# A change to a kernel

A Trainium2 kernel in raw Bass. Each change is traced through the code before it is run; then its result is given, and at the end why.

## The inputs

From the reference program:

~~~python
D_MODEL = 1024
BATCH = 1
SEQ = 256
DEPTH = 2
HEAD_DIM = 64
ROPE_THETA = 10000.0
NORM_EPS = 1e-6
A_HEADS = 8
IDX_HEADS = 4
IDX_DIM = 64
IDX_TOPK_MAX = 256
B_HEADS = 8
B_KV_HEADS = 2
WINDOW = 128
C_HEADS = 8
MOBA_BLOCK = 256
MOBA_TOPK = 3
C_Q_CHUNK = 64
Q_BLOCK = 128
N_BRANCH = 3
BRANCH_WIDTH = 8 * HEAD_DIM
D_FF = 4 * D_MODEL
IN_SIZES = (
    A_HEADS * HEAD_DIM, HEAD_DIM, HEAD_DIM,
    IDX_HEADS * IDX_DIM, IDX_DIM, IDX_HEADS,
    B_HEADS * HEAD_DIM, B_KV_HEADS * HEAD_DIM, B_KV_HEADS * HEAD_DIM,
    C_HEADS * HEAD_DIM, C_HEADS * HEAD_DIM, C_HEADS * HEAD_DIM,
    N_BRANCH * D_MODEL,
)
N_IN = sum(IN_SIZES)
kernel_name = 'hybrid_dsa_swa_moba_gated_block'
_drawn_inputs = setup_inputs
def setup_inputs(seed: int = 0) -> dict:
    key = jax.random.key(seed)
    ks = jax.random.split(key, 10)
    f32 = jnp.float32
    x = jax.random.normal(ks[0], (BATCH, SEQ, D_MODEL), f32)
    norm1 = 1.0 + 0.01 * jax.random.normal(ks[1], (DEPTH, D_MODEL), f32)
    w_in = jax.random.normal(ks[2], (DEPTH, D_MODEL, N_IN), f32) * D_MODEL ** -0.5
    sinks = 0.5 * jax.random.normal(ks[3], (DEPTH, B_HEADS), f32)
    w_branch = jax.random.normal(ks[4], (DEPTH, N_BRANCH, BRANCH_WIDTH, D_MODEL), f32) * BRANCH_WIDTH ** -0.5
    w_out = jax.random.normal(ks[5], (DEPTH, D_MODEL, D_MODEL), f32) * D_MODEL ** -0.5
    norm2 = 1.0 + 0.01 * jax.random.normal(ks[6], (DEPTH, D_MODEL), f32)
    w_ff1 = jax.random.normal(ks[7], (DEPTH, D_MODEL, D_FF), f32) * D_MODEL ** -0.5
    w_ff2 = jax.random.normal(ks[8], (DEPTH, D_FF, D_MODEL), f32) * D_FF ** -0.5
    norm_f = 1.0 + 0.01 * jax.random.normal(ks[9], (D_MODEL,), f32)
    return {'x': x, 'norm1': norm1, 'w_in': w_in, 'sinks': sinks, 'w_branch': w_branch,
            'w_out': w_out, 'norm2': norm2, 'w_ff1': w_ff1, 'w_ff2': w_ff2, 'norm_f': norm_f}
def setup_inputs(seed=0):
    import zlib
    import numpy as np
    out = dict(_drawn_inputs(seed))
    spreads = {}
    factors = {'norm1': 3.817, 'sinks': 6.477, 'norm2': 4.346, 'norm_f': 5.637}
    for name, (base, spread) in spreads.items():
        noise = np.random.default_rng([zlib.crc32(name.encode()), seed]).standard_normal(out[name].shape)
        drawn = base * np.exp(spread * noise) if base else spread * noise
        out[name] = __import__('jax').numpy.asarray(drawn.astype(out[name].dtype))
    for name, factor in factors.items():
        out[name] = (out[name] * factor).astype(out[name].dtype)
    return out
~~~

## The kernel

This version passes the check below. Parts that the changes do not touch are left out, as marked.

~~~python
from contextlib import ExitStack
import concourse.bass as bass
from concourse import mybir
F32 = mybir.dt.float32
F32R = mybir.dt.float32r
BF16 = mybir.dt.bfloat16
ALU = mybir.AluOpType
ACT = mybir.ActivationFunctionType
AX = mybir.AxisListType
P = 128
SEQ = 256
MT = SEQ // P
D = 1024
KT = D // P
HD = 64
DFF = 4096
LAYERS = 2
EPS = 1e-6
QKV = 3268
GATES = 3 * D
N_IN = QKV + GATES
CW = 512
KU = 4
SHORT = QKV % CW
CHUNKS = 1 + N_IN // CW
QKV_CHUNKS = 1 + QKV // CW
RING = 4
RAW = 2
FFC = DFF // CW
K_STRAIGHT = 10
K_GATES = 2 * QKV_CHUNKS
# ... lines 32 to 41 stand in the diff
C_Q, C_K, C_V = 1732, 2244, 2756
SCALE = HD ** -0.5
IDX_SCALE = (64 ** -0.5) * (4 ** -0.5)
TOPK = SEQ // 4
ROUNDS = TOPK // 8
TAKEN = -3.0e38
MASKED = -1.0e30
# ... lines 49 to 52 left out
BRANCH_INDEX = {"a": 0, "b": 1, "c": 2}
# ... lines 54 to 78 left out
def program(nc, x, norm1, w_in, sinks, w_branch, w_out, norm2, w_ff1, w_ff2, norm_f, rope, masks,
            identity, out):
    win_v = w_in.rearrange("l (k p) n -> p (l k) n", p=P)
    wbr_v = w_branch.rearrange("l b (k p) n -> p (l b k) n", p=P)
    wout_v = w_out.rearrange("l (k p) n -> p (l k) n", p=P)
    wup_v = w_ff1.rearrange("l (k p) n -> p (l k) n", p=P)
    wdown_v = w_ff2.rearrange("l (k p) n -> p (l k) n", p=P)
    x_v = x.rearrange("b (m p) d -> p (b m) d", p=P)
    out_v = out.rearrange("b (m p) d -> p (b m) d", p=P)
    with ExitStack() as ctx:
        def sb(name, shape, dt=F32):
            return ctx.enter_context(nc.sbuf_tensor(name, shape, dt))
        def sem(name):
            return ctx.enter_context(nc.semaphore(name))
        bank = [ctx.enter_context(nc.psum_tensor(f"bank{i}", [P, 512], F32)) for i in range(8)]
        raw = sb("raw", [P, RAW, KU, CW])
        w_hi = sb("w_hi", [P, RING, KU, CW], F32R)
        w_lo = sb("w_lo", [P, RING, KU, CW], F32R)
        xs = sb("xs", [P, MT, D])
        h_hi = sb("h_hi", [P, KT, SEQ], F32R)
# ... lines 99 to 106 stand in the diff
        gate_flat = gate[:, :, :].rearrange("p m n -> p (m n)")
        rt1 = gate_flat[:, 0:1280]
        rt2 = gate_flat[:, 1280:2560]
        relu_dots = gate_flat[:, 2560:2560 + 4 * 384].rearrange("p (h n) -> p h n", h=4)
        score = gate_flat[:, 5632:6016]
        picked = gate_flat[:, 5120:5504]
        up_relu = gate_flat[:, 0:1024].rearrange("p (m n) -> p m n", m=MT)
# ... lines 114 to 119 stand in the diff
        k_pair = sb("k_pair", [P, 4, MT, P])
        prob = sb("prob", [P, 2, 768])
        part = prob[:, :, :].rearrange("p a n -> p (a n)")[:, 0:1024].rearrange("p (m n) -> p m n", m=MT)
        prob_t = sb("prob_t", [P, 768])
        o_sb = sb("o_sb", [P, 2, 2, P])
        rope_sb = sb("rope_sb", [P, MT, 2, HD])
        causal_f = sb("causal_f", [P, 384])
        mask_b = sb("mask_b", [P, 3, 384], BF16)
        table_out = sb("table_out", [P, 1])
        causal_bias = sb("causal_bias", [P, 384])
        ident = sb("ident", [P, P])
        ident_neg = sb("ident_neg", [P, P], BF16)
        zeros = sb("zeros", [P, CW], BF16)
        top8 = sb("top8", [P, 2, 8])
# ... lines 134 to 141 stand in the diff
        row_max = sb("row_max", [P, 2, 4])
        neg_max = sb("neg_max", [P, 2, 4])
        row_sum = sb("row_sum", [P, 2, 4])
        sink_arg = sb("sink_arg", [P, 2, 4])
        sink_exp = sb("sink_exp", [P, 2, 4])
        row_inv = sb("row_inv", [P, 2, 4])
        raw_in = [sem(f"raw_in{i}") for i in range(RAW)]
        x_in = [sem(f"x_in{c}") for c in range(2)]
        ident_in, const_in, small_in, out_sent, gf_in = (sem(n) for n in (
            "ident_in", "const_in", "small_in", "out_sent", "gf_in"))
        hi_ready = sem("hi_ready")
        lo_ready = sem("lo_ready")
        mm_done = sem("mm_done")
        x_ready = sem("x_ready")
        const_ready = sem("const_ready")
        consts_set = sem("consts_set")
# ... lines 158 to 160 left out
        half_lo = sem("half_lo")
        ssq_ready = sem("ssq_ready")
        rstd_ready = sem("rstd_ready")
# ... lines 164 to 181 left out
        relu_ready = sem("relu_ready")
        sq_ready = sem("sq_ready")
        act_t = sem("act_t")
        act_t_hi = sem("act_t_hi")
# ... lines 186 to 192 stand in the diff
            return l * (2 * CHUNKS) + (n + 1)
        def unit_no(l, k, it=None):
            n = l * UNITS + k
            return n if it is None else n + it * RING
        def half_no(l, k, m, it=None):
            n = l * (2 * UNITS) + (2 * k + m + 1 + 2 * RING)
            return n if it is None else n + it * (2 * RING)
        class Count:
            def __init__(self, per_layer):
                self.per_layer, self.n = per_layer, 0
            def one_more(self):
                self.n += 1
# ... lines 205 to 226 stand in the diff
                        col = i * (2 * CW) + (SHORT + (j // 2) * CW)
                        load(l, 2 + j, win_v[:, bass.ds(l * KT + (j % 2) * KU, KU), bass.ds(col, CW)], it=i)
                for r in range(6):
                    c, b = r // 3, BRANCH_INDEX[BRANCHES[r % 3]]
                    load(l, K_BRANCH + r, wbr_v[:, bass.ds(l * 12 + b * KU, KU), c * CW:(c + 1) * CW])
                for r in range(4):
                    load(l, K_OUT + r, wout_v[:, bass.ds(l * KT + (r // 2) * KU, KU),
                                              (r % 2) * CW:(r % 2 + 1) * CW])
                for r in range(2):
# ... lines 236 to 255 stand in the diff
            act.dma_start(ident[:, :], identity).then_inc(ident_in, 16)
# ... lines 257 to 264 stand in the diff
                    n = n + it * (RING // RAW)
                act.wait_ge(raw_in[k % RAW], n * 16)
                act.wait_ge(mm_done, half_no(l, k - RING, 1, it))
                act.activation(w_hi[:, k % RING, :, 0:width], raw[:, k % RAW, :, 0:width],
                               ACT.Copy).then_inc(hi_ready, 1)
            def half_high(l, group, c, gains):
                for b in range(2):
                    act.wait_ge(half_t, l * 12 + (4 * group + 2 * c + b + 1))
                    src = bank[(6, 4)[c] + b]
                    kt = 4 * c + 2 * b
                    if gains is None:
                        act.activation(h_hi[:, kt:kt + 2, :], src[:, :].rearrange("p (a n) -> p a n", a=2),
                                       ACT.Copy, scale=0.5).then_inc(half_hi, 1)
                    else:
                        act.activation(h_hi[:, kt, :], src[:, 0:SEQ], ACT.Identity, bias=0.0,
                                       scale=gain[:, gains, kt:kt + 1])
# ... lines 281 to 290 stand in the diff
                if e < QKV_CHUNKS:
                    if e == 0:
                        dst, src = proj[:, m, 0:SHORT], src[:, 0:SHORT]
                    else:
                        lo = SHORT + (e - 1) * CW
                        dst = proj[:, m, lo:lo + CW]
                        src = src[:, :]
                    act.activation(dst, src, ACT.Identity, bias=0.0,
                                   scale=rstd[:, m:m + 1]).then_inc(proj_ready, 1)
                else:
                    g = e - QKV_CHUNKS
                    act.activation(gate[:, m, g * CW:(g + 1) * CW], src[:, :], ACT.Tanh, bias=0.0,
                                   scale=rstd_half[:, m:m + 1]).then_inc(proj_ready, 1)
            def take_t(l, kind, step):
# ... lines 305 to 311 left out
                else:
                    b, p = STEPS[step]
                    act.activation(br_hi[:, 4 * BRANCH_INDEX[b] + p, :], src, ACT.Copy).then_inc(t_taken, 1)
            def exponentials(l, s):
# ... lines 316 to 323 left out
                for n in range(4):
                    lo, w = (0, 256) if n < 2 else (256, 128)
                    act.activation(prob[:, par, 384 * (n % 2) + lo:384 * (n % 2) + lo + w],
                                   bank[2 + n % 2][:, lo:lo + w], ACT.Exp, bias=neg_max[:, par, n:n + 1],
                                   scale=SCALE, accum_out=row_sum[:, par, n:n + 1]).then_inc(exp_done, 1)
                if STEPS[s][0] == "b":
                    act.wait_ge(sink_arg_ready, l * 4 + (s - 2) + 1)
                    act.activation(sink_exp[:, par, :], sink_arg[:, par, :], ACT.Exp).then_inc(sink_exp_ready, 1)
# ... lines 332 to 347 stand in the diff
            with act.Fori(0, LAYERS) as l:
                high(l, 0, width=SHORT)
                act.wait_ge(small_in, l * 48 + 48)
                half_high(l, 0, 0, 0)
                high(l, 1, width=SHORT)
                half_high(l, 0, 1, 0)
                high(l, 2)
                sum_squares(l, 0)
                high(l, 3)
                act.wait_ge(rstd_ready, l * 2 + 1)
                for m in range(MT):
                    take_proj(l, 0, 1, m)
                with act.Fori(0, 2) as i:
                    for j in range(2):
                        high(l, 4 + 2 * j, it=i)
                        high(l, 5 + 2 * j, it=i)
                        for m in range(MT):
                            act.wait_ge(mm_done, half_no(l, 3 + 2 * j, m, i))
                            act.activation(proj[:, m, bass.ds(i * (2 * CW) + (SHORT + j * CW), CW)],
                                           bank[2 * (1 - j) + m][:, :], ACT.Identity, bias=0.0,
                                           scale=rstd[:, m:m + 1]).then_inc(proj_ready, 1)
                for u in range(K_OUT - K_STRAIGHT):
# ... lines 370 to 377 left out
                    last = k < K_BRANCH and k % 2 == 1
# ... lines 379 to 394 left out
                high(l, K_OUT + 2)
                high(l, K_OUT + 3)
                half_high(l, 1, 1, None)
                high(l, K_OUT + 4)
                high(l, K_OUT + 5)
# ... lines 400 to 418 stand in the diff
            for c in range(2):
                dve.wait_ge(x_in[c], 16)
                dve.sem_inc(x_ready, 2)
            def low(l, k, it=None, width=CW):
                dve.wait_ge(hi_ready, unit_no(l, k, it) + 1)
                dve.tensor_tensor(w_lo[:, k % RING, :, 0:width], raw[:, k % RAW, :, 0:width],
                                  w_hi[:, k % RING, :, 0:width].bitcast(F32),
                                  ALU.subtract).then_inc(lo_ready, 1)
            def half_low(l, group, c, gains):
                for b in range(2):
                    dve.wait_ge(half_hi, l * 12 + (4 * group + 2 * c + b + 1))
                    src = bank[(6, 4)[c] + b]
                    kt = 4 * c + 2 * b
                    if gains is None:
                        dve.scalar_tensor_tensor(
                            h_lo[:, kt:kt + 2, :], src[:, :].rearrange("p (a n) -> p a n", a=2), 0.5,
                            h_hi[:, kt:kt + 2, :].bitcast(F32), ALU.mult, ALU.subtract).then_inc(half_lo, 1)
                        continue
                    for a in range(2):
                        ins = dve.scalar_tensor_tensor(
# ... lines 439 to 445 stand in the diff
                    dve.tensor_tensor(cols, cols, bank[banks + m][:, :], ALU.add).then_inc(x_ready, 1)
            def maxima(l, own, s):
                par, b = s % 2, STEPS[s][0]
                dve.wait_ge(s_done, l * 2 * NS + 2 * s + 2)
# ... lines 450 to 453 left out
                dve.wait_ge(dve_step, own.value(l))
                if b != "b":
                    dve.tensor_scalar(neg_max[:, par, :], row_max[:, par, :], -SCALE, None,
                                      ALU.mult).then_inc(neg_ready, 1)
# ... lines 458 to 460 left out
                dve.scalar_tensor_tensor(
                    neg_max[:, par, :].rearrange("p (m h) -> p m h", m=2),
                    row_max[:, par, :].rearrange("p (m h) -> p m h", m=2), -SCALE, sk,
                    ALU.mult, ALU.min).then_inc(neg_ready, 1)
# ... lines 465 to 471 left out
            def inverse_sums(l, own, s):
                par = s % 2
                dve.wait_ge(exp_done, l * 4 * NS + 4 * s + 4)
                if STEPS[s][0] == "b":
                    dve.wait_ge(sink_exp_ready, l * 4 + (s - 2) + 1)
                    dve.tensor_tensor(row_sum[:, par, :], row_sum[:, par, :], sink_exp[:, par, :],
                                      ALU.add).then_inc(dve_step, own.one_more())
                    dve.wait_ge(dve_step, own.value(l))
                dve.reciprocal(row_inv[:, par, :], row_sum[:, par, :]).then_inc(dve_step, own.one_more())
                return own.n
            def normalise(l, own, s, n):
                par = s % 2
                dve.wait_ge(pv_done, l * NO + (s - 2) + 1)
                dve.wait_ge(dve_step, own.value(l, n))
                dve.tensor_tensor(
                    o_sb[:, par, :, :].rearrange("p m (h d) -> p (m h) d", h=2),
                    bank[7][:, 0:256].rearrange("p (a d) -> p a d", a=4),
                    row_inv[:, par, :].unsqueeze(2).to_broadcast([P, 4, HD]), ALU.mult).then_inc(o_ready, 1)
            def out_low(l, s):
# ... lines 491 to 493 left out
                kt = 4 * BRANCH_INDEX[b] + p
                dve.tensor_tensor(br_lo[:, kt, :], bank[6][:, 0:SEQ], br_hi[:, kt, :].bitcast(F32),
                                  ALU.subtract).then_inc(ot_lo, 1)
            def index_scores(l, own, s):
                dve.wait_ge(exp_done, l * 4 * NS + 4 * s + 4)
                for j in range(2):
                    h = 2 * s + j
                    for m, lo, w in ((1, 0, 256), (0, 256, 128)):
                        cols = score[:, lo:lo + w]
                        wt = proj[:, m, I_W + h:I_W + h + 1]
                        if h == 0:
                            dve.tensor_scalar(cols, relu_dots[:, h, lo:lo + w], wt, None,
                                              ALU.mult).then_inc(dve_step, own.one_more())
                        else:
                            dve.wait_ge(dve_step, own.value(l, own.n - 1))
                            dve.scalar_tensor_tensor(cols, relu_dots[:, h, lo:lo + w], wt, cols, ALU.mult,
                                                     ALU.add).then_inc(dve_step, own.one_more())
            def settled(l, own):
                dve.wait_ge(dve_step, own.value(l))
# ... lines 513 to 522 left out
            with dve.Fori(0, LAYERS) as l:
# ... lines 524 to 530 left out
                dve.tensor_scalar(sink_neg[:, :], sink_raw[:, :], -1.0, None,
                                  ALU.mult).then_inc(dve_step, own.one_more())
                low(l, 3)
                with dve.Fori(0, 2) as i:
                    for j in range(RING):
                        low(l, 4 + j, it=i)
                inverse = {}
                for u in range(K_OUT - K_STRAIGHT):
                    k = K_STRAIGHT + u
                    if 3 <= u <= NS:
                        maxima(l, own, u - 1)
                    low(l, k + 2)
# ... lines 543 to 549 stand in the diff
                        dve.wait_ge(dve_step, own.value(l))
                        dve.sem_inc(chosen, 1)
                    if 4 <= u <= NS + 1:
# ... lines 553 to 556 left out
                    if u == FIRST_A:
                        dve.wait_ge(dve_step, own.value(l))
                        dve.scalar_tensor_tensor(mask_b[:, 2, :], picked[:, :], TAKEN, causal_f[:, :],
                                                 ALU.is_gt, ALU.add).then_inc(chosen, 1)
# ... lines 561 to 564 left out
                    if k >= K_BRANCH:
                        r = k - K_BRANCH
                        c, b = r // 3, BRANCH_INDEX[BRANCHES[r % 3]]
                        for m in range(MT):
# ... lines 569 to 575 left out
                            dve.scalar_tensor_tensor(dst, gate[:, m, b * D + c * CW:b * D + (c + 1) * CW], 1.0,
                                                     bank[2 * (r % 2) + m][:, :], ALU.add,
                                                     ALU.mult).then_inc(part_ready, 1)
                    if k == K_BRANCH + 4:
                        half_low(l, 1, 0, None)
                assert own.n == DVE_PER_LAYER, (own.n, DVE_PER_LAYER)
                low(l, K_OUT + 2)
                low(l, K_OUT + 3)
                half_low(l, 1, 1, None)
                low(l, K_OUT + 4)
                add_to_x(l, 0, K_OUT + 2, 0)
                low(l, K_OUT + 5)
# ... lines 588 to 633 stand in the diff
                inverse_rms(l * 2 + 1, lambda n: l * POOL_PER_LAYER + n)
                for n, (col, heads, chunks, shared) in enumerate(sections):
                    if n:
# ... lines 637 to 639 left out
                    t1 = rt1[:, 0:2 * heads * HD].rearrange("p (m h d) -> p m h d", m=MT, d=HD)
# ... lines 641 to 647 left out
                    pool.tensor_tensor(t2[:, :, :, half:HD], v[:, :, :, 0:half],
                                       sn[:, :, :, half:HD].to_broadcast([P, MT, heads, half]),
                                       ALU.mult).then_inc(pool_step, 1)
                    pool.wait_ge(pool_step, l * POOL_PER_LAYER + (3 + n + 1))
# ... lines 652 to 656 left out
                    pool.tensor_tensor(v, t1, t2, ALU.add).then_inc(rope_done, 1)
                for r in range(6):
# ... lines 659 to 661 left out
                    for m in range(MT):
# ... lines 663 to 665 left out
                        cols = merged[:, m, c * CW:(c + 1) * CW]
                        pool.tensor_tensor(cols, cols, part[:, m, :], ALU.add).then_inc(part_added, 1)
                inverse_rms(l * 2 + 2, lambda n: l * POOL_PER_LAYER + (8 + n))
                def square(chunk, first=False):
                    for m in range(MT):
                        pool.wait_ge(relu_ready, l * 2 * FFC + chunk * 2 + m + 1)
                        if not first:
                            pool.wait_ge(act_t, l * 2 * FFC + chunk * 2)
# ... lines 674 to 694 stand in the diff
                                pauses[n // 4]()
                            n += 1
                            ins = pe.matmul(bank[banks + m][:, 0:width], a[:, kt, rows],
                                            w[:, slot, kt, 0:width],
                                            start=first and kt == 0 and p == 0,
                                            stop=last and kt == KU - 1 and p == 2)
                    ins.then_inc(mm_done, 1)
            def rows_of(t, n):
                return t[:, KU * n:KU * (n + 1), :]
            def transpose_half(l, group, c, src):
                for b in range(2):
                    for a in range(2):
                        for m in range(MT):
                            kt = 4 * c + 2 * b + a
# ... lines 709 to 736 left out
            def scores(l, s):
# ... lines 738 to 742 left out
                    pe.wait_ge(exp_done, l * 4 * NS + 4 * s)
                if s == FIRST_A:
                    pe.wait_ge(chosen, l * 2 + 2)
# ... lines 746 to 752 stand in the diff
                for m, keys, lo in ((1, 256, 0), (0, 128, 256)):
                    for j in range(2):
                        rows = slice(HD * j, HD * j + HD)
# ... lines 756 to 787 left out
            with pe.Fori(0, LAYERS) as l:
                pe.wait_ge(x_ready, l * 8 + 2)
                transpose_half(l, 0, 0, xs)
                for r in range(2):
                    pauses = {}
                    if r == 0:
                        def x_half():
# ... lines 795 to 803 stand in the diff
                        def free(m, j=j):
                            if j == 0:
                                pe.wait_ge(proj_ready, proj_no(l, 0) + i * 4)
                            if j == 2:
                                pe.wait_ge(proj_ready, proj_no(l, m + 1) + i * 4)
                        unit(l, 2 + j, rows_of(h_hi, j % 2), rows_of(h_lo, j % 2), banks, j % 2 == 0, j % 2 == 1,
                             it=i, free=free)
                for u in range(K_OUT - K_STRAIGHT):
                    k = K_STRAIGHT + u
                    pauses = {}
# ... lines 814 to 824 left out
                    if k < K_BRANCH:
                        e, r = k // 2, k % 2
                        def free(m):
                            if r == 0:
                                pe.wait_ge(proj_ready, proj_no(l, 2 * (e - 1) + m + 1))
# ... lines 830 to 840 left out
                    def free(m):
                        if r >= 2:
                            pe.wait_ge(part_ready, l * 12 + 2 * (r - 2) + m + 1)
                    if r == 4:
                        def merged_half():
                            pe.wait_ge(part_added, l * 8 + 4)
                            transpose_half(l, 1, 0, merged)
                        pauses[3] = merged_half
                    unit(l, k, rows_of(br_hi, b), rows_of(br_lo, b), 2 * (r % 2), True, True, free=free,
# ... lines 850 to 864 stand in the diff
                            transpose_half(l, 2, 0, xs)
                        pauses[2] = x_half
# ... lines 867 to 892 stand in the diff
                                kt = 2 * b + a
# ... lines 894 to 914 stand in the diff
    angle = np.arange(SEQ, dtype=np.float32)[:, None] * inv.astype(np.float32)[None, :]
    c, s = np.cos(angle), np.sin(angle)
# ... lines 917 to 923 stand in the diff
    for at, m, keys in ((0, 1, 256), (256, 0, 128)):
# ... lines 925 to 931 stand in the diff
    from concourse.bass_utils import run_bass_kernel_spmd
    def features_on_rows(a):
        return a.reshape(LAYERS, KT, P).transpose(2, 0, 1).reshape(P, LAYERS * KT)
# ... lines 935 to 945 left out
~~~

## The check

Each version is built for the chip and then run in the instruction-level simulator with its race detector on. The run must end, and the outputs must be finite and agree with the reference within bounds. A version can fail by a data race, a semaphore race, a deadlock, NaN or inf, wrong values, a read of memory that it has not written, or a refusal by the build. The simulator fills memory that was never written with NaN and refuses most reads of bytes that still belong to an earlier tile.

## Change 1, to the kernel above

~~~diff
--- before.py
+++ after.py
@@ -32,10 +32,12 @@
 K_BRANCH = K_GATES + 2 * (GATES // CW)
 K_OUT = K_BRANCH + 6
 K_UP0 = K_OUT + 4
-K_LOOP = K_UP0 + 2
-K_DOWN7 = K_LOOP + 4 * (FFC - 1)
+K_UP1 = K_UP0 + 2
+K_LOOP = K_UP1 + RING
+MLP_ROUNDS = (FFC - 2) // 2
+K_DOWN7 = K_UP1 + RING * (FFC - 1)
 UNITS = K_DOWN7 + 2
-assert UNITS % RING == 0 and (K_LOOP - 2) % RING == 0
+assert UNITS % RING == 0 and FFC % 2 == 0 and K_DOWN7 == K_LOOP + 2 * RING * MLP_ROUNDS
 A_Q, A_K, A_V = 0, 512, 576
 I_Q, I_K, I_W = 640, 896, 960
 B_Q, B_K, B_V = 964, 1476, 1604
@@ -99,8 +101,8 @@
         h_lo = sb("h_lo", [P, KT, SEQ], F32R)
         br_hi = sb("br_hi", [P, 12, SEQ], F32R)
         br_lo = sb("br_lo", [P, 12, SEQ], F32R)
-        act_hi = br_hi[:, 0:KU, :]
-        act_lo = br_lo[:, 0:KU, :]
+        act_hi = [br_hi[:, KU * n:KU * (n + 1), :] for n in range(2)]
+        act_lo = [br_lo[:, KU * n:KU * (n + 1), :] for n in range(2)]
         proj = sb("proj", [P, MT, QKV])
         merged = proj[:, :, 0:D]
         gate = sb("gate", [P, MT, GATES])
@@ -114,6 +116,7 @@
         up_sq = gate_flat[:, 1024:2048].rearrange("p (m n) -> p m n", m=MT)
         squares = gate_flat[:, 2048:4096].rearrange("p (m n) -> p m n", m=MT)
         gain_f = gate_flat[:, 4096:5120]
+        mask_f = gate_flat[:, 4096:4864].rearrange("p (a n) -> p a n", a=2)
         normed = gate_flat[:, 0:2048].rearrange("p (m n) -> p m n", m=MT)
         q_t = sb("q_t", [P, 2, SEQ])
         k_t = sb("k_t", [P, 2, SEQ])
@@ -134,8 +137,8 @@
         gain = sb("gain", [P, 2, KT])
         sink_neg = sb("sink_neg", [P, 8])
         sink_raw = sb("sink_raw", [P, 8])
-        consts = sb("consts", [P, 4, 2])
-        ssq = sb("ssq", [P, MT])
+        consts = sb("consts", [P, 2, MT])
+        ssq = sb("ssq", [P, 2, MT])
         var = sb("var", [P, 2, MT])
         rstd = sb("rstd", [P, MT])
         rstd_half = sb("rstd_half", [P, MT])
@@ -186,7 +189,8 @@
         act_t_lo = sem("act_t_lo")
         dve_step = sem("dve_step")
         pool_step = sem("pool_step")
-        y_ready = sem("y_ready")
+        gained = [sem(f"gained{c}") for c in range(2)]
+        y_ready = [sem(f"y_ready{m}") for m in range(MT)]
         table_ready = sem("table_ready")
         wait_passed = sem("wait_passed")
         def proj_no(l, n):
@@ -205,22 +209,23 @@
                 return 1
             def value(self, l, n=None):
                 return l * self.per_layer + (self.n if n is None else n)
+        CONSTS = 4
         DVE_PER_LAYER = 1 + 2 * 4 + 1 + 4 * ROUNDS + 4 * NO + 4 + NO
         POOL_PER_LAYER = 2 * 3 + 5
         block = ctx.enter_context(nc.Block())
         @block.sync
         def _(sp):
             sp.sem_inc(lo_ready, RAW)
-            for c in range(2):
-                sp.dma_start(xs[:, :, c * CW:(c + 1) * CW], x_v[:, :, c * CW:(c + 1) * CW]).then_inc(x_in[c], 16)
+            sp.dma_start(xs[:, :, 0:CW], x_v[:, :, 0:CW]).then_inc(x_in[0], 16)
             def load(l, k, source, it=None, width=CW):
                 sp.wait_ge(lo_ready, unit_no(l, k, it) + 1)
                 sp.dma_start(raw[:, k % RAW, :, 0:width], source).then_inc(raw_in[k % RAW], 16)
             with sp.Fori(0, LAYERS) as l:
-                load(l, 0, win_v[:, bass.ds(l * KT, KU), 0:SHORT], width=SHORT)
+                sp.wait_ge(lo_ready, unit_no(l, 0) + 1)
                 sp.dma_start(gain[:, 0, :], norm1[:, bass.ds(l * KT, KT)]).then_inc(small_in, 16)
                 sp.dma_start(gain[:, 1, :], norm2[:, bass.ds(l * KT, KT)]).then_inc(small_in, 16)
                 sp.dma_start(sink_raw[:, :], sinks[bass.ds(l, 1), :].to_broadcast([P, 8])).then_inc(small_in, 16)
+                load(l, 0, win_v[:, bass.ds(l * KT, KU), 0:SHORT], width=SHORT)
                 load(l, 1, win_v[:, bass.ds(l * KT + KU, KU), 0:SHORT], width=SHORT)
                 with sp.Fori(0, (K_BRANCH - 2) // RING) as i:
                     for j in range(RING):
@@ -236,20 +241,21 @@
                     load(l, K_UP0 + r, wup_v[:, bass.ds(l * KT + r * KU, KU), 0:CW])
                 with sp.Fori(0, FFC - 1) as i:
                     for r in range(2):
-                        load(l, K_LOOP + r, wup_v[:, bass.ds(l * KT + r * KU, KU), bass.ds((i + 1) * CW, CW)],
+                        load(l, K_UP1 + r, wup_v[:, bass.ds(l * KT + r * KU, KU), bass.ds((i + 1) * CW, CW)],
                              it=i)
                     for r in range(2):
-                        load(l, K_LOOP + 2 + r, wdown_v[:, bass.ds(l * (DFF // P) + i * KU, KU),
+                        load(l, K_UP1 + 2 + r, wdown_v[:, bass.ds(l * (DFF // P) + i * KU, KU),
                                                         r * CW:(r + 1) * CW], it=i)
                 for r in range(2):
                     load(l, K_DOWN7 + r, wdown_v[:, bass.ds(l * (DFF // P) + (FFC - 1) * KU, KU),
                                                  r * CW:(r + 1) * CW])
             sp.wait_ge(act_t, 2 * FFC * LAYERS)
             sp.dma_start(gain_f, norm_f.rearrange("(o n) -> o n", o=1).to_broadcast([P, D])).then_inc(gf_in, 16)
-            for m in range(MT):
-                sp.wait_ge(y_ready, m + 1)
-                sp.dma_start(out_v[:, m, :], normed[:, m, :]).then_inc(out_sent, 16)
-            sp.wait_ge(out_sent, 16 * MT)
+            for c in range(2):
+                sp.wait_ge(y_ready[0], c + 1)
+                sp.dma_start(out_v[:, 0, c * CW:(c + 1) * CW],
+                             normed[:, 0, c * CW:(c + 1) * CW]).then_inc(out_sent, 16)
+            sp.wait_ge(out_sent, 16 * 2 * MT)
         @block.scalar
         def _(act):
             act.sem_inc(proj_ready, 1)
@@ -257,8 +263,9 @@
             act.wait_ge(zero_ready, 1)
             act.activation(table_out[:, :], zeros[:, 0:1], ACT.Exp).then_inc(table_ready, 1)
             act.wait_ge(raw_in[0], 16)
+            act.dma_start(xs[:, :, CW:D], x_v[:, :, CW:D]).then_inc(x_in[1], 16)
             act.dma_start(rope_sb[:, :, :, :], rope).then_inc(const_in, 16)
-            act.dma_start(mask_b[:, 0:2, :], masks).then_inc(const_in, 16)
+            act.dma_start(mask_f, masks).then_inc(const_in, 16)
             def high(l, k, it=None, width=CW):
                 n = l * (UNITS // RAW) + (k // RAW + 1)
                 if it is not None:
@@ -281,10 +288,11 @@
                         act.activation(h_hi[:, kt + 1, :], src[:, SEQ:512], ACT.Identity, bias=0.0,
                                        scale=gain[:, gains, kt + 1:kt + 2]).then_inc(half_hi, 1)
             def sum_squares(l, which):
-                act.wait_ge(x_ready, l * 8 + 4 * (which + 1))
-                for m in range(MT):
-                    act.activation(squares[:, m, :], xs[:, m, :], ACT.Square,
-                                   accum_out=ssq[:, m:m + 1]).then_inc(ssq_ready, 1)
+                for c in range(2):
+                    act.wait_ge(x_ready, l * 8 + 4 * which + 2 * c + 2)
+                    for m in range(MT):
+                        act.activation(squares[:, m, c * CW:(c + 1) * CW], xs[:, m, c * CW:(c + 1) * CW],
+                                       ACT.Square, accum_out=ssq[:, c, m:m + 1]).then_inc(ssq_ready, 1)
             def take_proj(l, e, k, m, it=None):
                 act.wait_ge(mm_done, half_no(l, k, m, it))
                 src = bank[(2 * (e % 2) if e < 5 else 0) + m]
@@ -332,16 +340,16 @@
             def take_probs(l, s):
                 act.wait_ge(pt_done, l * 2 * NO + 2 * (s - 2) + 1)
                 act.activation(prob_t[:, 0:512], bank[4][:, :], ACT.Copy).then_inc(pt1_taken, 1)
-            def hidden_high(l, it):
+            def hidden_high(l, chunk, parity):
                 for b in range(2):
-                    act.wait_ge(act_t, l * 2 * FFC + it * 2 + b + 1)
-                    act.activation(act_hi[:, 2 * b:2 * b + 2, :],
+                    act.wait_ge(act_t, l * 2 * FFC + chunk * 2 + b + 1)
+                    act.activation(act_hi[parity][:, 2 * b:2 * b + 2, :],
                                    bank[6 + b][:, :].rearrange("p (a n) -> p a n", a=2),
                                    ACT.Copy).then_inc(act_t_hi, 1)
-            def take_up(l, k, it, chunk):
+            def take_up(l, k, chunk, it=None, first_chunk=False):
                 for m in range(MT):
                     act.wait_ge(mm_done, half_no(l, k + 1, m, it))
-                    if it is not None:
+                    if not first_chunk:
                         act.wait_ge(sq_ready, l * 2 * FFC + chunk * 2)
                     act.activation(up_relu[:, m, :], bank[m][:, :], ACT.Relu,
                                    scale=rstd[:, m:m + 1]).then_inc(relu_ready, 1)
@@ -400,19 +408,34 @@
                 half_high(l, 2, 0, 1)
                 half_high(l, 2, 1, 1)
                 sum_squares(l, 1)
-                high(l, K_LOOP)
-                high(l, K_LOOP + 1)
+                high(l, K_UP1)
+                high(l, K_UP1 + 1)
                 act.wait_ge(rstd_ready, l * 2 + 2)
-                take_up(l, K_UP0, None, 0)
-                hidden_high(l, 0)
-                with act.Fori(0, FFC - 1) as i:
-                    high(l, K_LOOP + 2, it=i)
-                    high(l, K_LOOP + 3, it=i)
-                    take_up(l, K_LOOP, i, i + 1)
-                    high(l, K_LOOP + 4, it=i)
-                    high(l, K_LOOP + 5, it=i)
-                    hidden_high(l, i + 1)
+                take_up(l, K_UP0, 0, first_chunk=True)
+                high(l, K_UP1 + 2)
+                hidden_high(l, 0, 0)
+                high(l, K_UP1 + 3)
+                take_up(l, K_UP1, 1)
+                high(l, K_UP1 + 4)
+                hidden_high(l, 1, 1)
+                high(l, K_UP1 + 5)
+                with act.Fori(0, MLP_ROUNDS) as i:
+                    for a in range(2):
+                        k = K_LOOP + RING * a
+                        high(l, k + 2, it=i * 2)
+                        high(l, k + 3, it=i * 2)
+                        take_up(l, k, i * 2 + (2 + a), it=i * 2)
+                        high(l, k + 4, it=i * 2)
+                        hidden_high(l, i * 2 + (2 + a), a)
+                        high(l, k + 5, it=i * 2)
             sum_squares(LAYERS - 1, 2)
+            act.wait_ge(rstd_ready, 2 * LAYERS + 1)
+            for c in range(2):
+                act.wait_ge(gained[c], MT)
+                cols = normed[:, 1, c * CW:(c + 1) * CW]
+                act.activation(cols, cols, ACT.Identity, bias=0.0, scale=rstd[:, 1:2]).then_inc(y_ready[1], 1)
+                act.wait_ge(y_ready[1], c + 1)
+                act.dma_start(out_v[:, 1, c * CW:(c + 1) * CW], cols).then_inc(out_sent, 16)
         @block.vector
         def _(dve):
             dve.memset(zeros[:, :], 0.0).then_inc(zero_ready, 1)
@@ -439,7 +462,7 @@
                             h_lo[:, kt + a, :], src[:, a * SEQ:(a + 1) * SEQ], gain[:, gains, kt + a:kt + a + 1],
                             h_hi[:, kt + a, :].bitcast(F32), ALU.mult, ALU.subtract)
                     ins.then_inc(half_lo, 1)
-            def add_to_x(l, c, k, banks, count=None):
+            def add_to_x(l, c, k, banks):
                 for m in range(MT):
                     dve.wait_ge(mm_done, half_no(l, k, m))
                     cols = xs[:, m, c * CW:(c + 1) * CW]
@@ -543,7 +566,7 @@
                     if 1 <= u <= 2:
                         index_scores(l, own, u - 1)
                     if u == 2:
-                        dve.wait_ge(const_ready, 3)
+                        dve.wait_ge(const_ready, CONSTS)
                         dve.wait_ge(dve_step, own.value(l))
                         dve.scalar_tensor_tensor(picked[:, :], score[:, :], IDX_SCALE, causal_bias[:, :],
                                                  ALU.mult, ALU.add).then_inc(dve_step, own.one_more())
@@ -588,46 +611,61 @@
                 half_low(l, 2, 0, 1)
                 add_to_x(l, 1, K_OUT + 3, 2)
                 half_low(l, 2, 1, 1)
-                low(l, K_LOOP)
-                low(l, K_LOOP + 1)
-                def hidden_low(chunk):
+                def hidden_low(chunk, parity):
                     for b in range(2):
                         dve.wait_ge(act_t_hi, l * 2 * FFC + chunk * 2 + b + 1)
-                        dve.tensor_tensor(act_lo[:, 2 * b:2 * b + 2, :],
+                        dve.tensor_tensor(act_lo[parity][:, 2 * b:2 * b + 2, :],
                                           bank[6 + b][:, :].rearrange("p (a n) -> p a n", a=2),
-                                          act_hi[:, 2 * b:2 * b + 2, :].bitcast(F32),
+                                          act_hi[parity][:, 2 * b:2 * b + 2, :].bitcast(F32),
                                           ALU.subtract).then_inc(act_t_lo, 1)
-                hidden_low(0)
-                with dve.Fori(0, FFC - 1) as i:
-                    for j in range(RING):
-                        low(l, K_LOOP + 2 + j, it=i)
-                    hidden_low(i + 1)
+                for j in range(3):
+                    low(l, K_UP1 + j)
+                hidden_low(0, 0)
+                low(l, K_UP1 + 3)
+                low(l, K_UP1 + 4)
+                hidden_low(1, 1)
+                low(l, K_UP1 + 5)
+                with dve.Fori(0, MLP_ROUNDS) as i:
+                    for a in range(2):
+                        for j in range(3):
+                            low(l, K_LOOP + RING * a + 2 + j, it=i * 2)
+                        hidden_low(i * 2 + (2 + a), a)
+                        low(l, K_LOOP + RING * a + 5, it=i * 2)
                 add_to_x(l, 0, K_DOWN7, 2)
                 add_to_x(l, 1, K_DOWN7 + 1, 4)
-            dve.wait_ge(rstd_ready, 2 * LAYERS + 1)
             dve.wait_ge(gf_in, 16)
             for m in range(MT):
-                dve.scalar_tensor_tensor(normed[:, m, :], xs[:, m, :], rstd[:, m:m + 1], gain_f,
-                                         ALU.mult, ALU.mult).then_inc(y_ready, 1)
+                dve.tensor_tensor(normed[:, m, CW:D], xs[:, m, CW:D], gain_f[:, CW:D],
+                                  ALU.mult).then_inc(gained[1], 1)
+            dve.wait_ge(rstd_ready, 2 * LAYERS + 1)
+            for c in range(2):
+                dve.wait_ge(gained[c], 1)
+                cols = normed[:, 0, c * CW:(c + 1) * CW]
+                dve.tensor_scalar(cols, cols, rstd[:, 0:1], None, ALU.mult).then_inc(y_ready[0], 1)
         @block.gpsimd
         def _(pool):
-            for n, value in enumerate((1.0 / D, EPS, -0.5, 0.5)):
+            for n, value in enumerate((-0.5, 0.5)):
                 pool.memset(consts[:, n, :], value).then_inc(consts_set, 1)
-            pool.wait_ge(consts_set, 4)
+            pool.wait_ge(consts_set, 2)
             pool.wait_ge(ident_in, 16)
             pool.tensor_scalar(ident_neg[:, :], ident[:, :], MASKED, None, ALU.mult).then_inc(const_ready, 1)
             pool.wait_ge(const_in, 32)
-            pool.tensor_copy(causal_f[:, :], mask_b[:, 0, :]).then_inc(const_ready, 1)
-            pool.tensor_scalar(causal_bias[:, :], mask_b[:, 0, :], MASKED, None, ALU.mult).then_inc(const_ready, 1)
-            def inverse_rms(count, done):
-                pool.wait_ge(ssq_ready, count * 2)
-                pool.tensor_tensor(var[:, 0, :], ssq[:, :], consts[:, 0, :], ALU.mult).then_inc(pool_step, 1)
+            pool.tensor_copy(mask_b[:, 0:2, :], mask_f).then_inc(const_ready, 1)
+            pool.tensor_copy(causal_f[:, :], mask_f[:, 0, :]).then_inc(const_ready, 1)
+            pool.tensor_scalar(causal_bias[:, :], mask_f[:, 0, :], MASKED, None, ALU.mult).then_inc(const_ready, 1)
+            def inverse_rms(count, done, final=False):
+                pool.wait_ge(ssq_ready, count * 4)
+                pool.tensor_tensor(var[:, 0, :], ssq[:, 0, :], ssq[:, 1, :], ALU.add).then_inc(pool_step, 1)
                 pool.wait_ge(pool_step, done(1))
-                pool.tensor_tensor(var[:, 1, :], var[:, 0, :], consts[:, 1, :], ALU.add).then_inc(pool_step, 1)
+                pool.tensor_scalar(var[:, 1, :], var[:, 0, :], 1.0 / D, EPS, ALU.mult, ALU.add).then_inc(pool_step, 1)
                 pool.wait_ge(pool_step, done(2))
-                pool.tensor_tensor(rstd[:, :], var[:, 1, :], consts[:, 2, :], ALU.pow).then_inc(pool_step, 1)
+                power = pool.tensor_tensor(rstd[:, :], var[:, 1, :], consts[:, 0, :], ALU.pow)
+                if final:
+                    power.then_inc(rstd_ready, 1)
+                    return
+                power.then_inc(pool_step, 1)
                 pool.wait_ge(pool_step, done(3))
-                pool.tensor_tensor(rstd_half[:, :], rstd[:, :], consts[:, 3, :], ALU.mult).then_inc(rstd_ready, 1)
+                pool.tensor_tensor(rstd_half[:, :], rstd[:, :], consts[:, 1, :], ALU.mult).then_inc(rstd_ready, 1)
             sections = ((A_Q, 9, 2, ((8, 0),)), (I_Q, 5, 3, ((4, 1),)), (B_Q, 10, 4, ((8, 2), (9, 3))),
                         (C_Q, 8, 5, ()), (C_K, 8, 6, ()))
             with pool.Fori(0, LAYERS) as l:
@@ -674,21 +712,30 @@
                         pool.tensor_tensor(up_sq[:, m, :], up_relu[:, m, :], up_relu[:, m, :],
                                            ALU.mult).then_inc(sq_ready, 1)
                 square(0, first=True)
-                with pool.Fori(0, FFC - 1) as i:
-                    square(i + 1)
-            inverse_rms(2 * LAYERS + 1, lambda n: LAYERS * POOL_PER_LAYER + n)
+                square(1)
+                with pool.Fori(0, MLP_ROUNDS) as i:
+                    for a in range(2):
+                        square(i * 2 + (2 + a))
+            pool.wait_ge(gf_in, 16)
+            pool.wait_ge(x_ready, LAYERS * 8 + 2)
+            for m in range(MT):
+                pool.tensor_tensor(normed[:, m, 0:CW], xs[:, m, 0:CW], gain_f[:, 0:CW],
+                                   ALU.mult).then_inc(gained[0], 1)
+            inverse_rms(2 * LAYERS + 1, lambda n: LAYERS * POOL_PER_LAYER + n, final=True)
         @block.tensor
         def _(pe):
             pe.wait_ge(ident_in, 16)
             pe.sem_inc(mm_done, 2 * RING)
             def unit(l, k, left_hi, left_lo, banks, first, last, it=None, width=CW, free=None, pauses=None,
-                     start_flag=None):
+                     left=None):
                 slot, n = k % RING, 0
                 pe.wait_ge(lo_ready, unit_no(l, k, it) + 1 + RAW)
                 for m in range(MT):
                     if free:
                         free(m)
                     for kt in range(KU):
+                        if left and m == 0 and kt % 2 == 0:
+                            left(kt // 2)
                         rows = slice(m * P, (m + 1) * P)
                         for p, (a, w) in enumerate(((left_hi, w_hi), (left_hi, w_lo), (left_lo, w_hi))):
                             if pauses and n % 4 == 0 and n // 4 in pauses:
@@ -746,7 +793,7 @@
                 kb = k_t[:, KEY_JOB[s] % 2, :]
                 if b != "i":
                     if s == 2:
-                        pe.wait_ge(const_ready, 3)
+                        pe.wait_ge(const_ready, CONSTS)
                     for j in range(2):
                         pe.matmul(bank[2 + j][:, 0:384], ident_neg[:, :],
                                   mask_b[:, {"c": 0, "b": 1, "a": 2}[b], :], start=True, stop=False)
@@ -795,9 +842,10 @@
                             pe.wait_ge(x_ready, l * 8 + 4)
                             transpose_half(l, 0, 1, xs)
                         pauses[4] = x_half
-                    pe.wait_ge(half_lo, l * 12 + 2 * r + 2)
+                    def left(b):
+                        pe.wait_ge(half_lo, l * 12 + 2 * r + b + 1)
                     unit(l, r, rows_of(h_hi, r), rows_of(h_lo, r), 0, r == 0, r == 1, width=SHORT,
-                         pauses=pauses)
+                         pauses=pauses, left=left)
                 with pe.Fori(0, 2) as i:
                     for j in range(RING):
                         banks = 2 - 2 * (j // 2)
@@ -850,15 +898,11 @@
                          pauses=pauses)
                 for r in range(4):
                     pauses = {}
-                    if r == 0:
-                        pe.wait_ge(half_lo, l * 12 + 6)
                     if r == 1:
                         def merged_half():
                             pe.wait_ge(part_added, l * 8 + 8)
                             transpose_half(l, 1, 1, merged)
                         pauses[2] = merged_half
-                    if r == 2:
-                        pe.wait_ge(half_lo, l * 12 + 8)
                     if r == 3:
                         def x_half():
                             pe.wait_ge(x_ready, l * 8 + 6)
@@ -867,26 +911,31 @@
                     def free(m):
                         if r < 2:
                             pe.wait_ge(part_ready, l * 12 + 8 + 2 * r + m + 1)
+                    def left(b):
+                        if r % 2 == 0:
+                            pe.wait_ge(half_lo, l * 12 + 4 + r + b + 1)
                     unit(l, K_OUT + r, rows_of(h_hi, r // 2), rows_of(h_lo, r // 2), 2 * (r % 2), r < 2, r >= 2,
-                         free=free, pauses=pauses)
-                def up(k, it=None, chunk=None):
+                         free=free, pauses=pauses, left=left)
+                def up(k, chunk, it=None, pause=None, first_chunk=False):
                     for r in range(2):
-                        def free(m):
-                            if r == 0 and chunk is not None:
-                                pe.wait_ge(relu_ready, l * 2 * FFC + chunk * 2)
                         pauses = {}
-                        if r == 0 and chunk is None:
+                        if first_chunk and r == 0:
                             def x_half():
                                 pe.wait_ge(x_ready, l * 8 + 8)
                                 transpose_half(l, 2, 1, xs)
                             pauses[3] = x_half
-                        if chunk is None:
-                            pe.wait_ge(half_lo, l * 12 + 10 + 2 * r)
+                        if r == 1 and pause:
+                            pauses[0] = pause
+                        def free(m):
+                            if r == 0 and not first_chunk:
+                                pe.wait_ge(relu_ready, l * 2 * FFC + chunk * 2)
+                        def left(b):
+                            if first_chunk:
+                                pe.wait_ge(half_lo, l * 12 + 8 + 2 * r + b + 1)
                         unit(l, k + r, rows_of(h_hi, r), rows_of(h_lo, r), 0, r == 0, r == 1, it=it, free=free,
-                             pauses=pauses)
+                             pauses=pauses, left=left)
                 def transpose_hidden(chunk):
-                    for m in range(MT):
-                        pe.wait_ge(sq_ready, l * 2 * FFC + chunk * 2 + 2)
+                    pe.wait_ge(sq_ready, l * 2 * FFC + chunk * 2 + 2)
                     for b in range(2):
                         for a in range(2):
                             for m in range(MT):
@@ -894,21 +943,28 @@
                                 ins = pe.transpose(bank[6 + b][:, a * SEQ + m * P:a * SEQ + (m + 1) * P],
                                                    up_sq[:, m, kt * P:(kt + 1) * P], ident[:, :])
                         ins.then_inc(act_t, 1)
-                def down(k, chunk, last, it=None):
-                    pe.wait_ge(act_t_lo, l * 2 * FFC + chunk * 2 + 2)
+                def down(k, chunk, parity, it=None, last=False):
                     for r in range(2):
-                        unit(l, k + r, act_hi, act_lo, 2 + 2 * r, False, last, it=it)
-                up(K_UP0)
+                        def left(b):
+                            if r == 0:
+                                pe.wait_ge(act_t_lo, l * 2 * FFC + chunk * 2 + b + 1)
+                        pauses = {}
+                        if r == 1 and not last:
+                            pauses[0] = lambda: transpose_hidden(chunk + 1)
+                        unit(l, k + r, act_hi[parity], act_lo[parity], 2 + 2 * r, False, last, it=it,
+                             pauses=pauses, left=left)
+                up(K_UP0, 0, first_chunk=True)
                 pe.wait_ge(zero_ready, 1)
-                pe.wait_ge(const_ready, 3)
+                pe.wait_ge(const_ready, CONSTS)
                 for n in range(2, 6):
                     pe.matmul(bank[n][:, :], ident_neg[:, :], zeros[:, :], start=True, stop=False)
-                transpose_hidden(0)
-                with pe.Fori(0, FFC - 1) as i:
-                    up(K_LOOP, it=i, chunk=i + 1)
-                    down(K_LOOP + 2, i, False, it=i)
-                    transpose_hidden(i + 1)
-                down(K_DOWN7, FFC - 1, True)
+                up(K_UP1, 1, pause=lambda: transpose_hidden(0))
+                down(K_UP1 + 2, 0, 0)
+                with pe.Fori(0, MLP_ROUNDS) as i:
+                    for a in range(2):
+                        up(K_LOOP + RING * a, i * 2 + (2 + a), it=i * 2)
+                        down(K_LOOP + RING * a + 2, i * 2 + (1 + a), 1 - a, it=i * 2)
+                down(K_DOWN7, FFC - 1, (FFC - 1) % 2, last=True)
 def rotation_table():
     import numpy as np
     inv = 1.0 / (np.float32(10000.0) ** (np.arange(0, HD, 2, dtype=np.float32) / np.float32(HD)))
@@ -917,7 +973,6 @@
     table = np.stack([np.concatenate([c, c], 1), np.concatenate([-s, s], 1)], 1)
     return np.ascontiguousarray(table.reshape(MT, P, 2, HD).transpose(1, 0, 2, 3).astype(np.float32))
 def mask_table():
-    import ml_dtypes
     import numpy as np
     row, key = np.arange(P)[:, None], np.arange(SEQ)[None, :]
     table = np.zeros((P, 2, 384), np.float32)
@@ -925,7 +980,7 @@
         diff = (row + m * P) - key[:, :keys]
         table[:, 0, at:at + keys] = diff < 0
         table[:, 1, at:at + keys] = (diff < 0) | (diff >= 128)
-    return table.astype(ml_dtypes.bfloat16)
+    return table
 def kernel(x, norm1, w_in, sinks, w_branch, w_out, norm2, w_ff1, w_ff2, norm_f):
     import numpy as np
     import concourse.bacc as bacc
~~~

### Trace

1. Hunks in order.
- Constants: K_OUT = 26+6 = 32, K_UP0 = 36, K_UP1 = 38, K_LOOP = 42, MLP_ROUNDS = 3, K_DOWN7 = 38+28 = 66, UNITS = 68.
- `act_hi`/`act_lo` each become two slices, of KU tiles each, of `br_hi`/`br_lo`.
- `mask_f` is a view of `gate_flat[4096:4864]`; `ssq` becomes [P,2,MT]; `consts` shrinks; `gained` and two `y_ready` are new.
- SP: the second half of x moves to the ACT queue, the small loads precede load 0, and the output is split.
- ACT: masks go to `mask_f`, `sum_squares` is split, the MLP is re-pipelined, and ACT produces output row tile 1.
- DVE: CONSTS = 4, MLP order, and a new tail that multiplies by the gain before rstd.
- Pool: mask copies, an `inverse_rms` that is shorter in its final call, unrolled `square`, and a gain multiply of columns 0:512.
- PE: `left` waits, transposes inside pauses, and a shifted `up`/`down` order.
- Host: float32 masks.

2. Unit numbers. The assert needs 68 % 4 = 0 and 66 = 42 + 2·4·3, both true. With `it=i*2`, a trip shifts units by 8. The last trip, i = 2, a = 1, reaches K_LOOP+4+5+16 = 67 = K_DOWN7+1. SP's loads run K_UP1 to K_UP1+27 = 65, then 66 and 67. The three streams agree.

3. Is `mask_f` overwritten before Pool has read it? The DMA writes flat columns 4096 to 4863 and Pool waits `const_in` 32. Pool's increments total 1+1+1+1 = 4 = CONSTS. Squares (2048 to 4095) do not touch it. The first tanh that lands there is g = 2 at m = 1, unit 19, u = 9. PE has by then waited `const_ready, CONSTS` at s = 2, and ACT waits for its matmuls. This closes at `if s == 2: pe.wait_ge(const_ready, CONSTS)`. The DRAM declaration for `masks` is in the left-out lines.

4. `sum_squares`. `x_ready` starts at 4 and gains 2 per `add_to_x`, 8 per layer. For which = 0, the waits are l·8+2 and +4; for which = 1, +6 and +8; the final call at l = 1 waits 18 and 20. These match. Each call increments `ssq_ready` four times, and Pool waits `count * 4`. Rewriting `ssq` for which = 1 follows ACT's `rstd_ready` wait. Could the early squares half overwrite a gate still read? x_ready l·8+6 follows mm_done of K_OUT+2, whose PE order follows `part_ready` l·12+12. No.

5. `left` waits. Group 0 gives half_lo 1, 2 for r = 0 and 3, 4 for r = 1. K_OUT gives 5, 6 and 7, 8. `up` on chunk 0 gives 9, 10 and 11, 12. Each increment covers kt = 4c+2b and the next, which is what `kt // 2` selects. The removed waits are all replaced.

6. MLP, first trips. PE runs up(38) for chunk 1, and its second unit, 39, opens with transpose_hidden(0), which waits sq_ready 2. ACT has by then issued take_up of chunk 0 and only high(40), whose slot belongs to finished unit 36. DVE needs lows 38, 39, 40 before hidden_low(0), and highs 38, 39, 40 precede hidden_high(0) on ACT. Unit 40 waits act_t_lo 1, 2. Unit 41 needs low(41), issued after hidden_low(0), and then transposes chunk 1. No cycle appears.

7. MLP, middle and last trips. At i = 0, a = 0: up(42) with relu_ready 4, then down(44) on chunk 1 with parity 1; its pause transposes chunk 2. ACT takes units 44, 45, take_up of chunk 2, unit 46 (slot of 42), hidden_high(2, 0), unit 47. `act_hi[0]` was read by down of chunk 0, earlier on PE than act_t of chunk 2, so no overwrite. Banks 6 and 7 are refilled only after `act_t_lo` of the previous chunk was waited. At i = 2, a = 1: up handles chunk 7, down handles chunk 6 with parity 0, and transposes chunk 7. K_DOWN7 uses parity 1, matching hidden_high(7, 1). No deadlock or parity error.

8. Output tail, Pool and ACT. Pool waits gf_in and `x_ready, LAYERS * 8 + 2` = 18, so the final columns 0:512 are complete. The gain DMA waits act_t 32, so `up_sq` has been read and `normed` (flat 0 to 2047) is free. `gained[0]` is raised only by Pool and `gained[1]` only by DVE. ACT waits gained 2, then rstd_ready 5, and waits its own y_ready before its DMA. These are ordered.

9. Output tail, DVE. The old code began with `dve.wait_ge(rstd_ready, 2 * LAYERS + 1)`, which comes after all the sums of squares and so after every write to `xs`. Now the sequence is `add_to_x(l, 1, K_DOWN7 + 1, 4)`, whose body is `dve.tensor_tensor(cols, cols, bank[banks + m][:, :], ALU.add).then_inc(x_ready, 1)`, then `dve.wait_ge(gf_in, 16)`, then `dve.tensor_tensor(normed[:, m, CW:D], xs[:, m, CW:D], gain_f[:, CW:D], ...)`. Is the read of `xs[:, m, 512:1024]` ordered after the add that wrote it?

10. `gf_in` comes from SP's DMA, which waits only `act_t` 32. That is reached by transpose_hidden(7), before K_DOWN7 and so before these adds. It orders nothing about them. The adds' completion is signalled on `x_ready` (19 and 20), and DVE does not wait on it. The rstd wait now stands after the multiplies. Program order is the only link.

11. Does program order suffice on this engine? The Trainium skill's VectorE page says that the DRAIN does not make a same-engine read-after-write safe and that a semaphore is wanted. It also measured one intervening op as removing the staleness. Here one op does lie between: add m=0, add m=1, multiply m=0, multiply m=1. That is a measured timing effect, while a race detector asks for a completion ordering. The kernel itself waits at the same distance: `index_scores` alternates two column ranges and still waits `own.value(l, own.n - 1)`, the op two back. The new tail likewise waits `gained[c]` before re-reading its own product. Both pairs of instructions lack such a wait, on every schedule.

12. Remaining places. `tensor_scalar(cols, cols, rstd[:, 0:1], None, ALU.mult)` on DVE waits gained[c] 1, which is m = 0, the half it reads. Pool's two-op `tensor_scalar` and float32-to-bf16 `tensor_copy` use SBUF only, so Pool's lack of PSUM access is not involved. In layer 1, the small loads keep the same lo_ready wait as before.

13. Weighing: the constants, MLP pipeline, squares and masks close. The one fault found is the final gain multiply on DVE, which reads `xs[:, m, CW:D]` with no wait on the completion of the adds just issued there, because the rstd wait that covered it was moved below. The values may well be right, but nothing orders the two accesses, so the forecast is a data race at the kernel's tail. The doubt is whether the detector accepts in-order DVE issue at that distance.

Verdict before the run: it fails with a data race (chance of passing: 13 in 100).

### Result

The version failed with a data race.

~~~text
RaceCondition: Single-core race (core 0)
READ(xs) without proper synchronization with prior op WRITE(xs) which is DVE instruction #566, but this READ is only synchronized with DVE instructions through #563.
Prior Instruction I-2326 : DVE TensorTensor wait:S[mm_done]>=R[DVE_tmp_2323] out=[dt.float32@xs_set+512:[[2048, 128], [1, 512]]] in=[dt.float32@xs_set+512:[[2048, 128], [1, 512]], dt.float32@bank4_set:[[512, 128], [1, 512]]] op=AluOpType.add  update:S[x_ready]++1
Current Instruction I-2334 : DVE TensorTensor wait:S[gf_in]>=16 out=[dt.float32@gate_set+512:[[6144, 128], [1, 512]]] in=[dt.float32@xs_set+512:[[2048, 128], [1, 512]], dt.float32@gate_set+4608:[[6144, 128], [1, 512]]] op=AluOpType.mult  update:S[gained1]++1
~~~

## Trying a fix

Steps 9 to 11 found it: I-2326, DVE #566, is the `bank4` add into `xs` at offset 512; I-2334 rereads those columns after `gf_in` alone, synchronised only through #563. DVE needs the adds' completion, `x_ready` 4+2·8 = 20, before its gain multiplies.

~~~diff
--- before.py
+++ after.py
@@ -634,4 +634,5 @@
                 add_to_x(l, 0, K_DOWN7, 2)
                 add_to_x(l, 1, K_DOWN7 + 1, 4)
+            dve.wait_ge(x_ready, LAYERS * 8 + 4)
             dve.wait_ge(gf_in, 16)
             for m in range(MT):
~~~

`x_ready` reaches exactly 20 when both last adds finish, so the new wait can pass and orders both row tiles' reads. No add depends on the waiting multiplies, so no cycle arises. Pool's columns already have their wait for 18, and the in-place products wait on `gained`. The remaining risk is a fault in the new tail that this message hid, such as the shared `normed` region or the split output DMAs; their printed waits appear complete. Chance of passing: 90 in 100.

The patched version passed the check.

The run confirms that DVE lacked a completion wait on its own adds; the patched version was not run on a chip. The wait cures the fault and keeps both gain multiplies ahead of the rstd wait. It is slightly wide: the m = 0 multiply needs only `x_ready` 19 but waits for 20. The pass covers the hunks together and proves none alone.

## Why change 1 failed

The rule, from the message and the VectorE page: queue order on DVE does not order a read after a write; a semaphore wait on the writer's completion does. Before the change, `dve.wait_ge(rstd_ready, 2 * LAYERS + 1)` stood first and covered the adds through ACT's sums of squares and Pool.

Chip (not run): one DVE op lies between each add and its multiply, and the skill page measured one intervening op as removing staleness, so harm is unclear.

The trace in hindsight. Steps 9 to 11 decided it, and their argument holds.

False: step 8, "ACT waits gained 2, then rstd_ready 5". The order is the reverse: `act.wait_ge(rstd_ready, 2 * LAYERS + 1)` stands before the loop, and `act.wait_ge(gained[c], MT)` is inside it. Both waits still precede the activation, so the step's conclusion holds.

Step 3 left the declaration of `masks` to left-out lines; the patched version built and passed with the float32 table. The result settles the doubt in step 13: the detector does not accept in-order issue with one op between as ordering.

To carry over. When a change moves a wait below other instructions of its queue, check which earlier accesses that wait covered, those of the same engine included, and whether any remaining wait covers the completion of those that touch what these instructions read or write.
